# A change to a kernel

A Trainium2 kernel in raw Bass. Each change is traced through the code before it is run; then its result is given, and at the end why.

## The inputs

From the reference program:

~~~python
D_MODEL = 1024
BATCH = 1
SEQ = 1024
DEPTH = 1
DEC_BATCH = 1
DEC_SEQ = 32
PAST_LEN = 128
CHUNK = 64
HEAD_DIM = 64
D_CONV = D_MODEL // 2
CONV_W = 3
SWA_HEADS = 8
SWA_KV = 2
WINDOW = 128
DSA_HEADS = 8
DSA_KV = 2
TOPK_MAX = 256
IDX_HEADS = 4
IDX_DIM = 64
QBLK = 128
D_FF = 2816
FFN_CONV_W = 3
EPS = 1e-6
NEG = -1e30
SCALE = HEAD_DIM ** -0.5
IDX_SCALE = IDX_DIM ** -0.5
SPLIT_SIZES = [D_CONV, D_CONV, D_CONV,
               SWA_HEADS * HEAD_DIM, SWA_KV * HEAD_DIM, SWA_KV * HEAD_DIM,
               DSA_HEADS * HEAD_DIM, DSA_KV * HEAD_DIM, DSA_KV * HEAD_DIM,
               IDX_HEADS * IDX_DIM, IDX_DIM, IDX_HEADS,
               D_MODEL, D_MODEL, D_MODEL]
SPLIT_POINTS = [int(v) for v in np.cumsum(SPLIT_SIZES)[:-1]]
P_IN = int(sum(SPLIT_SIZES))
kernel_name = 'hybrid_streaming_encoder_step'
_drawn_inputs = setup_inputs
def setup_inputs(seed: int = 0) -> dict:
    key = jax.random.key(seed)
    ks = jax.random.split(key, 24)
    def nrm(k, shape, scale):
        return jax.random.normal(k, shape, jnp.float32) * scale
    swa_cache = min(WINDOW, PAST_LEN)
    return {
        'x_prompt': nrm(ks[0], (BATCH, SEQ, D_MODEL), 1.0),
        'x_sample': nrm(ks[1], (DEC_BATCH, DEC_SEQ, D_MODEL), 1.0),
        'state_conv_a': nrm(ks[2], (DEPTH, DEC_BATCH, CONV_W - 1, D_CONV), 0.5),
        'cache_swa_k': nrm(ks[3], (DEPTH, DEC_BATCH, swa_cache, SWA_KV, HEAD_DIM), 1.0),
        'cache_swa_v': nrm(ks[4], (DEPTH, DEC_BATCH, swa_cache, SWA_KV, HEAD_DIM), 1.0),
        'cache_dsa_k': nrm(ks[5], (DEPTH, DEC_BATCH, PAST_LEN, DSA_KV, HEAD_DIM), 1.0),
        'cache_dsa_v': nrm(ks[6], (DEPTH, DEC_BATCH, PAST_LEN, DSA_KV, HEAD_DIM), 1.0),
        'cache_idx_k': nrm(ks[7], (DEPTH, DEC_BATCH, PAST_LEN, IDX_DIM), 1.0),
        'state_ffn_conv': nrm(ks[8], (DEPTH, DEC_BATCH, FFN_CONV_W - 1, D_FF), 1.0),
        'norm_mix': 1.0 + nrm(ks[9], (DEPTH, D_MODEL), 0.1),
        'w_in': nrm(ks[10], (DEPTH, D_MODEL, P_IN), D_MODEL ** -0.5),
        'conv_a': nrm(ks[11], (DEPTH, CONV_W, D_CONV), 0.5),
        'w_a_out': nrm(ks[12], (DEPTH, D_CONV, D_MODEL), D_CONV ** -0.5),
        'attn_sinks': nrm(ks[13], (DEPTH, SWA_HEADS), 0.5),
        'w_swa_o': nrm(ks[14], (DEPTH, SWA_HEADS * HEAD_DIM, D_MODEL), (SWA_HEADS * HEAD_DIM) ** -0.5),
        'w_dsa_o': nrm(ks[15], (DEPTH, DSA_HEADS * HEAD_DIM, D_MODEL), (DSA_HEADS * HEAD_DIM) ** -0.5),
        'w_out': nrm(ks[16], (DEPTH, D_MODEL, D_MODEL), D_MODEL ** -0.5),
        'norm_ffn': 1.0 + nrm(ks[17], (DEPTH, D_MODEL), 0.1),
        'w_gate': nrm(ks[18], (DEPTH, D_MODEL, D_FF), D_MODEL ** -0.5),
        'w_up': nrm(ks[19], (DEPTH, D_MODEL, D_FF), D_MODEL ** -0.5),
        'conv_ffn': nrm(ks[20], (DEPTH, FFN_CONV_W, D_FF), 0.5),
        'w_down': nrm(ks[21], (DEPTH, D_FF, D_MODEL), D_FF ** -0.5),
        'norm_final': 1.0 + nrm(ks[22], (D_MODEL,), 0.1),
    }
def setup_inputs(seed=0):
    import zlib
    import numpy as np
    out = dict(_drawn_inputs(seed))
    spreads = {}
    factors = {'attn_sinks': 45.146}
    for name, (base, spread) in spreads.items():
        noise = np.random.default_rng([zlib.crc32(name.encode()), seed]).standard_normal(out[name].shape)
        drawn = base * np.exp(spread * noise) if base else spread * noise
        out[name] = __import__('jax').numpy.asarray(drawn.astype(out[name].dtype))
    for name, factor in factors.items():
        out[name] = (out[name] * factor).astype(out[name].dtype)
    return out
~~~

## The kernel

This version passes the check below. Parts that the changes do not touch are left out, as marked.

~~~python
from contextlib import ExitStack, contextmanager
import concourse.bass as bass
from concourse import mybir
ALU = mybir.AluOpType
ACT = mybir.ActivationFunctionType
F32 = mybir.dt.float32
F32R = mybir.dt.float32r
BF16 = mybir.dt.bfloat16
P = 128
D = 1024
KT = D // P
SEQ, DEC = 1024, 32
TOK = SEQ + DEC
BANK = 512
NB = 3
PIECE = TOK // NB
NT = SEQ // P
D_CONV = 512
CT = D_CONV // P
HD = 64
NH, NKV = 8, 2
NJ = NH // NKV
# ... lines 23 to 33 left out
C_AB, C_AC, C_AX = 0, 512, 1024
# ... lines 35 to 42 left out
J_WG = J_B + NJ + 2
J_GB = J_WG + KT - 2
J_C = J_GB + 2 * KT
J_SG = J_C + NJ + 2
J_BC = J_SG + NB * KT
J_WO = J_BC + KT
# ... lines 49 to 56 left out
V_NORM, V_CA, V_CF = 0, KT, KT + 3 * CT
V_NF = V_CF + 3 * FT
# ... lines 59 to 62 left out
N_COLS = N_CF + 4 * FT
# ... lines 64 to 71 left out
ROUNDS = ((0, 256), (256, 768), (768, TOK))
SPARSE_ORDER = (0, 1, 4, 5, 6, 7, 3, 2)
MM_US = 0.461e-3
def sparse_slots():
    places = [(-1, 0)]
    weights = [KT * 3 * ROUNDS[0][1] * MM_US]
    steps = [2] + [max((i + 2) // 2, 1) for i in range(NT) for _ in range(NKV * 2)]
    total = sum(3 * KT * KT * (b - a) * MM_US for a, b in ROUNDS) - weights[0]
# ... lines 80 to 86 stand in the diff
    for place, weight in zip(places, weights):
        due += weight
        tiles, ended = 0, None
        while at < len(costs) and ended is None and spent + costs[at][0] / 2 <= due:
            spent += costs[at][0]
            tiles += 1
            at += 1
            if at % KT == 0:
                ended = costs[at - 1][1]
        out[place] = (tiles, ended)
    last = places[-1]
    assert len(costs) - at <= KT, (len(costs), at)
    if at < len(costs):
        assert out[last][1] is None
        out[last] = (out[last][0] + len(costs) - at, costs[-1][1])
    return out
SPARSE_SLOTS = sparse_slots()
# ... lines 104 to 121 left out
        self.eng, self.sem, self.n, self.marked = eng, sem, 0, 0
# ... lines 123 to 126 left out
    def wait(self, mark=None):
# ... lines 128 to 136 left out
def build(nc, ins, outs):
    with ExitStack() as ctx:
        def sem(name):
            return ctx.enter_context(nc.semaphore(name))
        base = (nc.sbuf_base + 63) // 64 * 64
        UNIT = 4 * TOK
        def place(name, shape, dt, units, extra=0):
            return nc.alloc_sbuf_tensor_at(name, shape, dt, offset=base + int(units * UNIT) + extra)
# ... lines 145 to 165 left out
        Q_HI = place("q_hi", [P, NJ, TOK], F32R, 24)
        K_HI = place("k_hi", [P, TOK], F32R, 28)
        K_LO = place("k_lo", [P, TOK], F32R, 29)
# ... lines 169 to 174 stand in the diff
        MASK_T = place("key_mask_copy", [P, D], BF16, 38, 14336)
        GATE0 = place("gates_round0", [P, KT, ROUNDS[0][1]], F32, 34, 2 * SEL_COLS)
        GATES = place("gates_in_h", [P, 2 * KT, TOK], F32, 0)
        S_SB = place("idx_scores", [P, 2, D], F32, 38, 4608)
        KI_ROWS = place("idx_k_rows", [P, NT + 1, HD], F32, 38, 4608 + 8192)
# ... lines 180 to 185 left out
        U = place("conv_in", [P, TOK + 4], F32, 42, 2 * 4256)
        T3 = place("t3", [P, TOK + 4], F32, 42, 3 * 4256)
        QS2 = place("sample_idx_q", [P, 2, P], F32, 42, 8704 + 1664)
# ... lines 189 to 196 stand in the diff
        K_T = place("k_columns", [P, TOK], F32, 38)
        V_T = place("v_columns", [P, TOK], F32, 38, 8192)
# ... lines 199 to 203 left out
        KS = place("sample_k", [P, PAST + DEC], F32, 38, 32768)
# ... lines 205 to 211 left out
        def keep(name, cols, rows=P):
# ... lines 213 to 229 left out
        VC = keep("cache_v_rows", P)
        VS = keep("sample_v_rows", P)
# ... lines 232 to 237 left out
        PS = ctx.enter_context(nc.psum_tensor("ps", [P, 8, BANK], F32))
        raw_full = [sem("raw_full0"), sem("raw_full1")]
        hi_ready, lo_ready = sem("hi_ready"), sem("lo_ready")
# ... lines 241 to 258 left out
        probs = [sem("probs_ready0"), sem("probs_ready1")]
        piece_done, gate_out, merged = sem("piece_done"), sem("gate_out"), sem("merged")
# ... lines 261 to 267 stand in the diff
        ss_done, ss_var, ss_pow, ss_rstd, rb_done, rb_ready = (
            sem(n) for n in ("ss_done", "ss_var", "ss_pow", "ss_rstd", "rb_done", "rb_ready"))
# ... lines 270 to 280 left out
        w_b = ins["w_swa_o"][0].rearrange("(g j d) n -> g d j n", g=NKV, d=HD)
# ... lines 282 to 303 left out
        def group(k, rows=P):
# ... lines 305 to 309 left out
        def pairs(kind, first):
            x, q, o = first
            out = []
            for i in [NT] + list(range(NT)):
                sample = i == NT
                window = kind == "window"
                for g in range(1 if sample else NKV):
                    for half in range(1 if sample else 2):
# ... lines 318 to 334 left out
                        chunks = [list(range(a, min(a + size, blocks))) for a in range(0, blocks, size)]
# ... lines 336 to 342 left out
        WINDOW, _next = pairs("window", (0, 0, 0))
        SPARSE, _next = pairs("sparse", _next)
        for kind in (WINDOW, SPARSE):
            for r, pair in enumerate(kind):
                if pair["window"]:
                    pair["at"], pair["ahead"] = (0, 12288 // 4, 14336 // 4)[r % 3], 2
                elif pair["sample"] or pair["i"] < 5:
                    pair["at"], pair["ahead"] = 5120 // 4 * (r % 3), 2
                else:
                    pair["at"], pair["ahead"] = 8192 // 4 * ((r + 1) % 2), 1
                former = kind[max(r - (3 if pair["ahead"] == 2 else 2), 0)]
                pair["free"] = former["q"] + len(former["chunks"]) if r >= 3 else 0
        def front(ps, y):
            found = [p for z, p in enumerate(ps) if z - p["ahead"] == y]
            return found[0] if found else None
        def probs_of(pair, h):
            a = pair["at"] + h * pair["n"]
            return PR[:, a:a + pair["n"]]
        def scores_of(pair, h):
            if pair["window"] and not pair["sample"]:
                return PS[:, 2 * (pair["x"] % 2), h * 2 * P:h * 2 * P + pair["n"]]
# ... lines 364 to 374 stand in the diff
        R_IDX_C, R_IDX_W, R_IDX_K = 0, 1, 2
        R_B_C, R_B_V = 5, 7
# ... lines 377 to 382 left out
        def idx_steps(m):
            return [(c, t) for c, (job, t) in enumerate(SLOTS) if job == m]
# ... lines 385 to 387 left out
        def _(sp):
# ... lines 389 to 395 left out
            def small(dst, src, s):
                sp.dma_start(dst, src).then_inc(s, 16)
# ... lines 398 to 407 left out
            def load(k, dst_src):
                for dst, src in dst_src:
                    sp.dma_start(dst, src).then_inc(raw_full[k], 16)
            def plain(k, src, tiles=KT):
                half = tiles // 2
# ... lines 413 to 418 left out
            for m in range(3 * CT):
                t, at = m // 3, (C_AB, C_AC, C_AX)[m % 3]
# ... lines 421 to 471 left out
            sp.wait_ge(job_done, J_WO - 1)
            for i in range(0, NT, 2):
                src = ins["x_prompt"][0, i * P:(i + 2) * P, :].rearrange("(t p) d -> p t d", p=P)
                sp.dma_start(XR[:, i:i + 2, :], src).then_inc(xr_in[i // 2], 16)
            sp.dma_start(XR[0:DEC, NT, :], x_rows(NT)).then_inc(xr_in[NT // 2], 16)
# ... lines 477 to 498 left out
        def _(pool):
            step = Steps(pool, pool_step)
            def load(dst, src, s):
                pool.dma_start(dst, src).then_inc(s, 16)
# ... lines 503 to 507 left out
            def power(src, dst, ready, done, n):
                pool.wait_ge(ready, n)
                nc.gpsimd.tensor_tensor(dst, src[0], src[1], ALU.pow).then_inc(done, 1)
            def half(rows):
# ... lines 512 to 516 left out
            def split(n0, i, k):
                pool.wait_ge(hi_ready, n0 + 2 * i + k)
                nc.gpsimd.tensor_tensor(WLO[:, k, :, :], RAW[:, k, :, :], WHI[:, k, :, :].bitcast(F32),
                                        ALU.subtract).then_inc(lo_ready, 1)
            def gates(n0):
                with pool.Fori(0, KT) as j:
                    split(n0, j, 1)
                    split(n0, j + 1, 0)
            def kv(d):
                return d.rearrange("t g d -> t (g d)")
            for n in range(1, J_B + 1):
                split(0, n // 2, n % 2)
                if n == J_A + 8:
# ... lines 530 to 532 left out
                    pool.dma_start(outs[14][0, 0], KI_ROWS[0:DEC, NT, :]).then_inc(stored[0], 16)
            for n in range(J_B + 1, J_WG + 1):
                split(0, n // 2, n % 2)
                if n == J_B + 1:
# ... lines 537 to 541 left out
                    for src, o_s in ((KC, 10), (VC, 11)):
                        pool.dma_start(kv(outs[o_s][0, 0])[0:P - DEC, :], src[DEC:P, :]).then_inc(stored[1], 16)
            pool.wait_ge(rows_out, R_B_V + 3)
            for new, o_p, o_s in ((K_ROWS, 3, 10), (V_ROWS, 4, 11)):
                pool.dma_start(kv(outs[o_p][0, 0]), new[:, NT - 1, :]).then_inc(stored[1], 16)
                pool.dma_start(kv(outs[o_s][0, 0])[P - DEC:P, :], new[0:DEC, NT, :]).then_inc(stored[1], 16)
# ... lines 548 to 552 left out
            def late_gate(q):
# ... lines 554 to 556 left out
                gate = LATE[:, w % 2, p, :]
                step.mark(nc.gpsimd.tensor_tensor(gate, gate, acc, ALU.mult))
                step.wait()
# ... lines 560 to 565 stand in the diff
                    normalise(WINDOW[y + 1])
                if y == 0:
# ... lines 568 to 575 stand in the diff
                nc.gpsimd.tensor_tensor(acc, acc, tokens(T1[:, 0:TOK]), ALU.add).then_inc(merged, 1)
            split(J_GB, 0, 1)
            split(J_GB, 1, 0)
            with pool.Fori(1, KT) as j:
                split(J_GB, j, 1)
                add(j - 1)
                split(J_GB, j + 1, 0)
            add(KT - 1)
            pool.wait_ge(job_done, J_GB + 1)
# ... lines 585 to 587 left out
            for n in range(J_C + 1, J_SG + 1):
                split(0, n // 2, n % 2)
            pool.wait_ge(rows_out, R_C_V + 3)
            for new, o_p, o_s in ((K_ROWS, 5, 12), (V_ROWS, 6, 13)):
# ... lines 592 to 598 stand in the diff
                                    ss[0:96, 3, 0:1].broadcast_to([96, 11]), ALU.pow).then_inc(ss_pow, 1)
            pool.wait_ge(rb_ready, 3)
            at = 0
            for g, nf in enumerate(FFN_GROUPS):
                with pool.Fori(0, nf) as f:
                    pool.wait_ge(silu_done, f + (at + 1))
                    nc.gpsimd.tensor_tensor(T0[:, 0:TOK], T0[:, 0:TOK], T3[:, 0:TOK],
                                            ALU.mult).then_inc(silu_scaled, 1)
                at += nf
            power((ss[:, 1, 0:NT + 1], half(P).broadcast_to([P, NT + 1])), ss[:, 2, 0:NT + 1], y_var, y_pow, 1)
            pool.wait_ge(state_out, 1)
            rows = U[0:N_COLS, 0:P]
            for at, width, o_p, o_s in ((N_CA, CT, 2, 9), (N_CF, FT, 8, 15)):
                for s, o in ((0, o_p), (1, o_s)):
                    a = at + 2 * s * width
                    pool.dma_start(tile_rows(outs[o][0, 0]), rows[a:a + 2 * width, :]).then_inc(states_out, 16)
# ... lines 615 to 619 left out
        def _(pe):
# ... lines 621 to 704 left out
            def gates(n0, hi, lo, ready, count):
                with pe.Fori(0, KT) as j:
                    project(n0, j, 0, H_HI, H_LO)
                    pe.wait_ge(ready, count)
                    project(n0, j, 1, hi, lo, tiles=CT)
# ... lines 710 to 782 left out
            def qk(pair, h):
# ... lines 784 to 788 left out
                if pair["sample"]:
                    pe.wait_ge(staged, 5 if pair["window"] else 7)
                    rows = slice(HD * h, HD * (h + 1))
                    last = nc.tensor.matmul(scores_of(pair, h), QS[rows, :], KS[rows, :], start=True, stop=True)
                else:
                    rows = slice(HD * pair["g"], HD * (pair["g"] + 1))
                    j, at = 2 * pair["half"] + h, pair["i"] * P
# ... lines 796 to 803 left out
            def pt(pair, c):
# ... lines 805 to 810 left out
                for at, b in enumerate(pair["chunks"][c]):
                    rows = DEC if pair["sample"] and b == 1 else P
                    for h in range(2):
                        last = h == 1 and b == pair["chunks"][c][-1]
                        transpose(PS[0:rows, 4 + q % 2, (2 * at + h) * P:(2 * at + h + 1) * P],
                                  probs_of(pair, h)[:, b * P:b * P + rows], pt_done if last else None)
            def pv(pair, c):
                q, g = pair["q"] + c, pair["g"]
                pe.wait_ge(pt_hi, q + 1)
                pe.wait_ge(pt_lo, q + 1)
# ... lines 821 to 827 stand in the diff
                        v, rows = (VC[:, :], P) if b == 0 else (VS[0:DEC, :], DEC)
                        for h in range(NKV):
                            last = nc.tensor.matmul(PS[:, sums_bank(pair, h), 0:P], v, PT_S[0:rows, q % 2, h * P:(h + 1) * P],
                                                    start=b == 0, stop=b == 1)
# ... lines 832 to 843 stand in the diff
                    qk(pair, 0)
                    qk(pair, 1)
                fill(EARLY_UNITS[1])
                for y, pair in enumerate(ps):
# ... lines 848 to 854 left out
                    if y > 0:
                        pv(ps[y - 1], len(ps[y - 1]["chunks"]) - 1)
                    for c in range(1, len(pair["chunks"])):
# ... lines 858 to 862 left out
            def attend_sparse(ps):
# ... lines 864 to 866 left out
                for y, pair in enumerate(ps):
# ... lines 868 to 872 left out
                    for c in range(len(pair["chunks"])):
# ... lines 874 to 877 left out
                        elif y > 0:
                            pv(ps[y - 1], len(ps[y - 1]["chunks"]) - 1)
# ... lines 880 to 883 left out
                pv(last, len(last["chunks"]) - 1)
                pe.wait_ge(masked, 2 * (last["x"] + 1))
# ... lines 886 to 895 stand in the diff
                def run():
                    pe.wait_ge(xr_in[i // 2], 16)
# ... lines 898 to 903 left out
            project(J_WO, 0, 0, M_HI, M_LO, ready=(m_lo, 0), order=SPARSE_ORDER, between={t: x_tile(t - 5) for t in (5, 6, 7)})
            project(J_WO, 0, 1, M_HI, M_LO, between={t: x_tile(t + 3) for t in range(6)})
            with pe.Fori(1, KT // 2) as i:
                for k in range(2):
                    project(J_WO, i, k, M_HI, M_LO)
# ... lines 909 to 955 left out
        def _(act):
            def copy(out, in_):
                return nc.scalar.activation(out, in_, ACT.Copy)
            def split(n0, i, k):
                act.wait_ge(raw_full[k], 32 * (n0 // 2 + i + k))
                if not (isinstance(i, int) and n0 + 2 * i + k <= 2):
                    act.wait_ge(job_done, n0 + 2 * i + k - 2)
                copy(WHI[:, k, :, :], RAW[:, k, :, :]).then_inc(hi_ready, 1)
# ... lines 964 to 967 left out
            def h_high(i):
                r = rows_of(i)
                act.wait_ge(h_t, i + 1)
                src = PS[:, 2 * (i % 3):2 * (i % 3) + 2, :].rearrange("p b (j t) -> p (b j) t", t=P)
                copy(H_HI[:, :, i * P:i * P + r], src[:, :, 0:r]).then_inc(h_hi, 1)
# ... lines 973 to 987 left out
            copy(VEC[:, VEC_ROWS:VEC_ROWS + S_ROWS], PS[:, 6, P:P + S_ROWS]).then_inc(tables_ready, 1)
            split(0, 0, 1)
            for n in range(1, J_A):
# ... lines 991 to 993 left out
                if n < 3:
                    for p0 in (0, HD):
                        rows = slice(p0, p0 + HD)
# ... lines 997 to 1004 left out
            def idx_relus(m):
# ... lines 1006 to 1012 left out
                for c, _ in idx_steps(m):
# ... lines 1014 to 1018 left out
                    src = PS[:, 6:8, :].rearrange("p b n -> p (b n)")[:, 0:n]
                    nc.scalar.activation(S_SB[:, c % 2, 0:n], src, ACT.Relu).then_inc(idx_relu, 1)
# ... lines 1021 to 1027 left out
            def a_high(t):
                act.wait_ge(a_sum, t + 1)
                apart(act)
                copy(tile_at(A_HI, t), tokens(T1[:, 0:TOK])).then_inc(a_hi, 1)
            for m in range(3 * CT):
# ... lines 1033 to 1038 left out
                if m % 3 == 0:
                    act.wait_ge(a_lo, t + 1)
                    copy(tokens(T0[:, 0:TOK]), group(k)).then_inc(taken[k], 1)
                elif m % 3 == 1:
                    copy(tokens(T1[:, 0:TOK]), group(k)).then_inc(taken[k], 1)
# ... lines 1044 to 1046 left out
            nc.scalar.activation(tokens(T0[:, 0:TOK]), group(0), ACT.Tanh, scale=0.5).then_inc(taken[0], 1)
            for n in range(J_GA + 1, J_B):
                following(0, n // 2, n % 2)
                if J_GA + 1 < n < J_B - 1:
                    done(0, n // 2, n % 2)
                    copy(tile_at(MACC, n - J_GA - 1), group(n % 2)).then_inc(taken[n % 2], 1)
            done(J_B - 2, 0, 1)
            act.wait_ge(taken[1], evicted(J_GA + 1))
            nc.scalar.activation(tokens(T0[:, 0:TOK]), group(1), ACT.Tanh, scale=0.5).then_inc(gate_out, 1)
            def late_gate(q):
# ... lines 1057 to 1065 left out
                nc.scalar.activation(LATE[:, w % 2, p, :], piece_bank(q), ACT.Tanh, scale=0.5).then_inc(gate_out, 1)
                if p == NB - 1 and w < len(LATE_GATES) - 1:
                    split(J_WG, w // 2 + 1, w % 2)
            def sparse_gates(y, c):
                ended = SPARSE_SLOTS[y, c][1]
# ... lines 1071 to 1078 left out
                nc.scalar.activation(out, fit(PS[:, 6, 0:b - a]), ACT.Tanh, scale=0.5).then_inc(taken[n % 2], 1)
                split(0, n // 2 + 1, n % 2)
            def gates(n0):
                with act.Fori(0, KT) as j:
                    following(n0, j, 0)
                    done(n0, j, 0)
                    act.wait_ge(taken[1], n0 // 2 + j)
                    nc.scalar.activation(tokens(T0[:, 0:TOK]), group(0), ACT.Tanh, scale=0.5).then_inc(taken[0], 1)
                    following(n0, j, 1)
            def attention_jobs(n0, side, r_c, k_tiles):
# ... lines 1089 to 1093 left out
                copy(tokens(K_HI[:, :]), group(0)).then_inc(q_hi, 1)
                following(n0, 0, 1)
                done(n0, 0, 1)
                copy(tokens(V_T[:, :]), group(1)).then_inc(taken[1], 1)
                for m in range(NJ):
                    i, k = 1 + m // 2, m % 2
                    following(n0, i, k)
                    if m == 0:
                        act.wait_ge(rows_t, r_c + 1)
                        copy(KS[:, 0:PAST], PS[:, 6 + r_c % 2, 0:PAST]).then_inc(rows_out, 1)
# ... lines 1104 to 1108 left out
                    copy(tokens(Q_HI[:, m, :]), group(k)).then_inc(q_hi, 1)
            def rows_from(dst, tiles, r, side):
                for m, (a, b) in enumerate(tiles):
                    act.wait_ge(rows_t, r + m + 1)
                    bank = 6 + (r + m) % 2
                    if b - a == 2:
                        copy(dst[:, a, :], PS[:, bank, 0:P])
                        copy(dst[0:DEC, a + 1, :], PS[0:DEC, bank, P:2 * P]).then_inc(rows_out, 1)
                        continue
# ... lines 1118 to 1124 stand in the diff
                    copy(dst[0:n, a:b, :], src).then_inc(rows_out, 1)
            def exp(pair, h):
                x, ub = pair["x"], pair["ub"]
                act.wait_ge(negated, 2 * x + (2 if pair["window"] else h + 1))
# ... lines 1129 to 1131 left out
                if h == 1 and pair["window"]:
                    act.wait_ge(sink_shift, x + 1)
                    nc.scalar.activation(stat[:, ub, 4, :], stat[:, ub, 3, :], ACT.Exp).then_inc(sink_exp, 1)
            def normalise(pair, h):
                act.wait_ge(inverse, 2 * pair["x"] + h + 1)
                p = probs_of(pair, h)
                nc.scalar.activation(p, p, ACT.Copy, scale=stat[:, pair["ub"], 5, h:h + 1]).then_inc(probs[h], 1)
            def pt_high(pair, c):
                q = pair["q"] + c
                act.wait_ge(pt_done, q + 1)
                if q >= 2:
                    act.wait_ge(pv_done, q - 1)
                if pair["sample"]:
                    rows = DEC if c == 1 else P
                    copy(PT_S[0:rows, q % 2, 0:P], PS[0:rows, 4 + q % 2, 0:P]).then_inc(pt_hi, 1)
# ... lines 1147 to 1157 stand in the diff
                    exp(pair, 0)
                    exp(pair, 1)
                normalise(ps[0], 1)
                for y, pair in enumerate(ps):
# ... lines 1162 to 1167 left out
                        exp(ahead, 0)
                    for c in range(1, len(pair["chunks"])):
# ... lines 1170 to 1181 stand in the diff
                sparse_gates(-1, 0)
                for pair in ps[0:2]:
# ... lines 1184 to 1186 left out
                for y, pair in enumerate(ps):
                    ahead, count = front(ps, y), len(pair["chunks"])
                    after = ps[y + 1] if y + 1 < len(ps) else None
                    sparse_gates(y, 0)
                    for c in range(max(count, 4)):
                        if c < count:
                            pt_high(pair, c)
                            sparse_gates(y, c + 1)
# ... lines 1195 to 1205 stand in the diff
            gates(J_GB)
            attention_jobs(J_C, 2, R_C_C, TRIPLES)
            attend_sparse(SPARSE)
# ... lines 1209 to 1213 left out
            for m in range(KT):
                n = J_BC + m
                if m > 0:
                    merged_high(m - 1)
                if n + 2 <= J_WO:
# ... lines 1219 to 1221 left out
            act.wait_ge(taken[(J_WO - 1) % 2], evicted(J_WO - 1))
            following(J_WO, 0, 0)
            for i in range(NT + 1):
                r = rows_of(i)
                act.wait_ge(xr_t, i + 1)
                src = PS[:, 6:8, :].rearrange("p b (j t) -> p (b j) t", t=P)
                copy(X2[:, :, i * P:i * P + r], src[:, :, 0:r]).then_inc(xr_out, 1)
            def residual(i, k):
                j = 2 * i + k
                act.wait_ge(taken[k], J_WO // 2 + i + k)
                apart(act)
                nc.scalar.activation(tile_at(G_HI, j), tile_at(X2, j), ACT.Copy,
                                     scale=vec_at(j, V_NORM)).then_inc(g_hi, 1)
# ... lines 1235 to 1244 left out
            def ffn(g, f, f0):
# ... lines 1246 to 1255 left out
                copy(tile_at(F_HI, f), tokens(T0[:, 0:TOK])).then_inc(f_hi, 1)
            f0 = 0
            for g, nf in enumerate(FFN_GROUPS):
# ... lines 1259 to 1263 left out
                count = KT // 2
# ... lines 1265 to 1269 left out
            def final(i, k):
# ... lines 1271 to 1273 left out
                nc.scalar.activation(tile_at(XG, j), tile_at(X2, j), ACT.Copy,
                                     scale=vec_at(j, V_NF)).then_inc(y_columns, 1)
# ... lines 1276 to 1287 left out
            copy(U[0:N_COLS, 0:P], PS[0:N_COLS, 6, 0:P]).then_inc(state_out, 1)
            act.wait_ge(y_rstd, 1)
            for i in range(0, NT + 1, 2):
                r = rows_of(i)
                act.wait_ge(y_t, i + 1)
                nc.scalar.activation(Y[0:r, i, :],
                                     PS[0:r, 2 * (i % 3):2 * (i % 3) + 2, :].rearrange("p b n -> p (b n)"),
                                     ACT.Copy, scale=ss[0:r, 2, i:i + 1]).then_inc(y_ready[0], 1)
        @block.vector
        def _(dve):
            step = Steps(dve, vector_step)
            V_ = nc.vector
            def split(n0, i, k):
                dve.wait_ge(hi_ready, n0 + 2 * i + k)
                V_.tensor_tensor(WLO[:, k, :, :], RAW[:, k, :, :], WHI[:, k, :, :].bitcast(F32),
                                 ALU.subtract).then_inc(lo_ready, 1)
# ... lines 1304 to 1328 left out
            def h_low(i):
                r = rows_of(i)
                dve.wait_ge(h_hi, i + 1)
                src = PS[:, 2 * (i % 3):2 * (i % 3) + 2, :].rearrange("p b (j t) -> p (b j) t", t=P)[:, :, 0:r]
# ... lines 1333 to 1366 left out
            for n in range(1, J_A):
# ... lines 1368 to 1375 left out
                for p0 in (0, HD):
                    rows, other = slice(p0, p0 + HD), slice(HD - p0, 2 * HD - p0)
# ... lines 1378 to 1380 left out
                at = SEQ - 2 * PIECE
# ... lines 1382 to 1424 left out
            def to_mask(i):
# ... lines 1426 to 1433 left out
                copy = MASK_T[:, 0:(i + 1) * P]
# ... lines 1435 to 1465 left out
            for m in range(3 * CT):
# ... lines 1467 to 1483 left out
                V_.tensor_tensor(tile_at(A_LO, t), tokens(T1[:, 0:TOK]),
                                 tile_at(A_HI, t).bitcast(F32), ALU.subtract).then_inc(a_lo, 1)
            def gates(n0, before=(), later=()):
                with dve.Fori(0, KT) as j:
                    with step.loop(j, KT, 2 * sum(rounds for _, rounds in (*before, *later))):
                        if before:
                            select(*before)
                        if later:
                            select(*later)
                        done(n0, j, 1)
                        dve.wait_ge(taken[0], n0 // 2 + j)
                        dve.wait_ge(merged, j + len(LATE_GATES) * (NB - 1))
                        V_.scalar_tensor_tensor(tokens(T1[:, 0:TOK]), tokens(T0[:, 0:TOK]), 1.0, group(1), ALU.add,
                                                ALU.mult).then_inc(taken[1], 1)
            def sparse_merge():
                def low(m):
                    dve.wait_ge(m_hi, m + 1)
                    j = SPARSE_ORDER[m]
                    V_.scalar_tensor_tensor(tile_at(M_LO, j), tokens(merge_at(m)), 0.5,
                                            tile_at(M_HI, j).bitcast(F32), ALU.mult, ALU.subtract).then_inc(m_lo, 1)
                for m, j in enumerate(SPARSE_ORDER):
                    n = J_BC + m
                    done(0, n // 2, n % 2)
                    if m == 0:
                        for k in range(2):
                            dve.wait_ge(taken[k], evicted(J_BC - 2 + k))
# ... lines 1510 to 1519 left out
                    V_.tensor_tensor(tokens(merge_at(m)), tile_at(MACC, j), tokens(T1[:, 0:TOK]),
                                     ALU.add).then_inc(sum_ready, 1)
# ... lines 1522 to 1524 left out
            def attention_jobs(n0, side, r_v, *work):
                heads = (NJ + 1) * (side - 1)
                def low(n, out, high):
                    dve.wait_ge(q_hi, heads + n + 1)
                    V_.tensor_tensor(out, group(k), high.bitcast(F32), ALU.subtract).then_inc(taken[k], 1)
                for m in range(NJ + 2):
                    k = m % 2
                    if m == 2:
                        dve.wait_ge(rows_out, (R_B_C if side == 1 else R_C_C) + 1)
                        V_.tensor_copy(KS[:, PAST:PAST + DEC], K_T[:, SEQ:TOK]).then_inc(staged, 1)
                    if m == 4:
# ... lines 1536 to 1543 stand in the diff
                        to_mask(SEL[2])
                    if m == 0:
                        low(0, tokens(K_LO[:, :]), tokens(K_HI[:, :]))
# ... lines 1547 to 1550 left out
                V_.tensor_tensor(QS[:, :].rearrange("p (j t) -> p j t", t=DEC),
                                 Q_HI[:, :, SEQ:TOK].bitcast(F32), Q_LO[:, :, SEQ:TOK].bitcast(F32),
                                 ALU.add).then_inc(staged, 1)
            def mask_max(pair, h):
                x, ub, n, window = pair["x"], pair["ub"], pair["n"], pair["window"]
                dve.wait_ge(s_done, 2 * x + (2 if window else h + 1))
# ... lines 1557 to 1580 left out
            def window_step(ahead, after, pair):
# ... lines 1582 to 1601 left out
                if ahead:
                    dve.wait_ge(negated, 2 * x + 2)
                    V_.tensor_tensor(stat[:, ub, 3, :], stat[:, ub, 1, :], ahead["sinks"],
                                     ALU.add).then_inc(sink_shift, 1)
            def pt_low(pair, c):
                q = pair["q"] + c
                if pair["sample"]:
                    rows = DEC if c == 1 else P
                    dve.wait_ge(pt_hi, q + 1)
                    V_.tensor_copy(PT_S[0:rows, q % 2, P:2 * P], PS[0:rows, 4 + q % 2, P:2 * P]).then_inc(pt_lo, 1)
                else:
                    n = 2 * P * len(pair["chunks"][c])
                    dve.wait_ge(pt_hi, q + 1)
# ... lines 1615 to 1625 stand in the diff
                    if window:
                        window_step(pair, None, None)
# ... lines 1628 to 1630 left out
                if window:
# ... lines 1632 to 1635 left out
                for y, pair in enumerate(ps):
                    ahead, count = front(ps, y), len(pair["chunks"])
# ... lines 1638 to 1688 left out
            dve.wait_ge(lo_ready, J_WO)
# ... lines 1690 to 1692 left out
            def residual(i, k):
                    j = 2 * i + k
                    done(J_WO, i, k)
                    V_.tensor_tensor(tile_at(X2, j), group(k), tile_at(X2, j), ALU.add).then_inc(taken[k], 1)
                    dve.wait_ge(taken[k], J_WO // 2 + i + k)
                    dve.wait_ge(g_hi, j + 1)
                    V_.scalar_tensor_tensor(tile_at(G_LO, j), tile_at(X2, j), vec_at(j, V_NORM),
                                            tile_at(G_HI, j).bitcast(F32), ALU.mult,
                                            ALU.subtract).then_inc(g_lo, 1)
                    dve.wait_ge(res_sq, j + 1)
                    dve.wait_ge(ssq_sum, j + 1)
                    V_.tensor_tensor(T0[:, 0:TOK], T0[:, 0:TOK], T1[:, 0:TOK], ALU.add).then_inc(ssq_sum, 1)
# ... lines 1705 to 1710 left out
            def second_norm():
                dve.wait_ge(ss_done, 1)
                V_.tensor_scalar(ss[0:96, 1, 0:11], PS[0:96, 6, 0:11], 1.0 / D, EPS,
                                 ALU.mult, ALU.add).then_inc(ss_var, 1)
# ... lines 1715 to 1791 left out
def kernel(**inputs):
# ... lines 1793 to 1798 left out
    for name in _INS:
        a = _np.ascontiguousarray(inputs[name])
        arrays[f"in_{name}"] = a
        ins[name] = nc.dram_tensor(f"in_{name}", a.shape, _mybir.dt.from_np(a.dtype), kind="ExternalInput").ap()
# ... lines 1803 to 1807 left out
~~~

## The check

Each version is built for the chip and then run in the instruction-level simulator with its race detector on. The run must end, and the outputs must be finite and agree with the reference within bounds. A version can fail by a data race, a semaphore race, a deadlock, NaN or inf, wrong values, a read of memory that it has not written, or a refusal by the build. The simulator fills memory that was never written with NaN and refuses most reads of bytes that still belong to an earlier tile.

## Change 1, to the kernel above

~~~diff
--- before.py
+++ after.py
@@ -80,7 +80,9 @@
     for y, count in enumerate(steps):
         for c in range(count + 1):
             places.append((y, c))
-            weights.append(total / len(steps) / (count + 1))
+            weights.append((0.7 if count == 1 else 0.0) if c == 0 else (1.2, 1.2, 1.1, 0.95)[count - 1])
+    scale = total / sum(weights[1:])
+    weights[1:] = [w * scale for w in weights[1:]]
     costs = [(3 * (b - a) * MM_US, q) for r, (a, b) in enumerate(ROUNDS)
              for q in range(KT * r, KT * r + KT) for t in range(KT)]
     out, at, spent, due = {}, 0, 0.0, 0.0
@@ -169,6 +171,7 @@
         Q_LO = place("q_lo", [P, NJ, TOK], F32R, 30)
         O_HI = place("attn_hi", [P, NJ, TOK], F32R, 24)
         O_LO = place("attn_lo", [P, NJ, TOK], F32R, 30)
+        O_SUM = place("attn_sum", [P, NJ, TOK], F32, 30)
         G_LO = place("h2_lo", [P, KT, TOK], F32R, 24)
         MASK = place("key_mask", [P, SEL_COLS], F32, 34)
         MASK16 = place("key_mask_16", [P, SEL_COLS], BF16, 34)
@@ -189,8 +192,7 @@
         WS = place("sample_idx_w", [IDXH, P], F32, 42, 8704 + 2688)
         KSI = place("sample_idx_keys", [P, PAST + DEC], F32, 42, 8704)
         KCI = place("cache_idx_k_rows", [P, P], F32, 42, 8704 + 640)
-        V_HI = place("v_hi", [P, NT, P], F32R, 38)
-        V_LO = place("v_lo", [P, NT, P], F32R, 38, 4 * NT * P)
+        V_PARTS = place("v_parts", [P, NT, NKV * P], F32R, 38)
         PT_HI = place("probs_t_hi", [P, 2, BANK], F32R, 38, 8192)
         PT_LO = place("probs_t_lo", [P, 2, BANK], F32R, 38, 8192 + 4096)
         PT_S = place("probs_t_sample", [P, 2, BANK], F32, 38, 8192)
@@ -261,7 +263,7 @@
         masks_out = sem("masks_out")
         pt_done, pt_hi, pt_lo, pv_done = sem("pt_done"), sem("pt_hi"), sem("pt_lo"), sem("pv_done")
         v_hi, v_lo = sem("v_hi"), sem("v_lo")
-        o_hi, o_lo = sem("o_hi"), sem("o_lo")
+        o_part, o_sum, o_hi, o_lo = sem("o_part"), sem("o_sum"), sem("o_hi"), sem("o_lo")
         xr_in = [sem(f"xr_in{k}") for k in range(NT // 2 + 1)]
         xr_t, xr_out = sem("xr_t"), sem("xr_out")
         g_hi, g_lo, res_sq, ssq_sum = sem("g_hi"), sem("g_lo"), sem("res_sq"), sem("ssq_sum")
@@ -364,11 +366,17 @@
             return PS[:, 2 * h:2 * h + 2, :].rearrange("p b n -> p (b n)")[:, 0:pair["n"]]
         def sums_bank(pair, g):
             return 6 + g if pair["window"] else 3 if pair["sample"] and g == 1 else 7
-        def attn_sums(pair, g):
-            rows, n = slice(HD * g, HD * (g + 1)), DEC if pair["sample"] else P
-            at = pair["i"] * P
-            return (PS[rows, sums_bank(pair, g), 0:NJ * n].rearrange("p (j t) -> p j t", j=NJ),
-                    O_HI[rows, :, at:at + n], O_LO[rows, :, at:at + n])
+        def value_parts(a, b, high):
+            parts = V_PARTS[:, a:b, :].rearrange("p t (q d) -> p t q d", d=HD)
+            return parts[:, :, 0:4:3, :] if high else parts[:, :, 1:3, :]
+        def attn_rows(buf, pair, g):
+            n = DEC if pair["sample"] else P
+            return buf[HD * g:HD * (g + 1), :, pair["i"] * P:pair["i"] * P + n]
+        def attn_bank(pair, g, rows_of_group):
+            r, n = HD * rows_of_group, DEC if pair["sample"] else P
+            return PS[r:r + HD, sums_bank(pair, g), 0:NJ * n].rearrange("p (j t) -> p j t", j=NJ)
+        def parts_before(pair):
+            return pair["o"] if pair["window"] else pair["o"] - 1
         def groups_of(pair):
             return range(NKV) if pair["sample"] else [pair["g"]]
         X_BATCHES = [(0, 2), (2, 4), (4, 6), (6, NT + 1)]
@@ -560,6 +568,12 @@
                 nc.gpsimd.tensor_tensor(acc, acc, gate, ALU.add).then_inc(taken[w % 2] if p == NB - 1 else merged, 1)
                 if p == NB - 1 and w < len(LATE_GATES) - 1:
                     split(J_WG, w // 2 + 1, w % 2)
+            def output(pair):
+                if pair["sample"] or pair["half"] == 1 and pair["g"] == NKV - 1:
+                    at = slice(pair["i"] * P, pair["i"] * P + (DEC if pair["sample"] else P))
+                    pool.wait_ge(o_hi, pair["o"] + 1)
+                    nc.gpsimd.tensor_tensor(O_LO[:, :, at], O_SUM[:, :, at], O_HI[:, :, at].bitcast(F32),
+                                            ALU.subtract).then_inc(o_lo, 1)
             normalise(WINDOW[0])
             for y in range(len(WINDOW)):
                 if y + 1 < len(WINDOW):
@@ -568,8 +582,12 @@
                     split(J_WG, 0, 1)
                 for q in pieces_of(y - 1) if y > 0 else ():
                     late_gate(q)
+                if y > 2:
+                    output(WINDOW[y - 3])
             for q in pieces_of(len(WINDOW) - 1):
                 late_gate(q)
+            for pair in WINDOW[-3:]:
+                output(pair)
             def add(j):
                 pool.wait_ge(taken[1], J_GB // 2 + j + 1)
                 acc = tile_at(MACC, j)
@@ -592,7 +610,21 @@
                 out = kv(outs[o_p][0, 0]).rearrange("(t p) d -> p t d", p=P)
                 pool.dma_start(out, new[:, 0:NT, :]).then_inc(stored[2], 16)
                 pool.dma_start(kv(outs[o_s][0, 0]), new[0:DEC, NT, :]).then_inc(stored[2], 16)
-            for n in range(J_SG + 1, J_WO + 1):
+            def sparse_split(y, c):
+                ended = SPARSE_SLOTS[y, c][1]
+                if ended is not None:
+                    n = J_SG + ended + 2
+                    split(0, n // 2, n % 2)
+            split(J_SG, 0, 1)
+            sparse_split(-1, 0)
+            for y, pair in enumerate(SPARSE):
+                for c in range(len(pair["chunks"]) + 1):
+                    sparse_split(y, c)
+                if y > 1:
+                    output(SPARSE[y - 2])
+            for pair in SPARSE[-2:]:
+                output(pair)
+            for n in range(J_BC + 2, J_WO + 1):
                 split(0, n // 2, n % 2)
             pool.wait_ge(ss_var, 1)
             nc.gpsimd.tensor_tensor(ss[0:96, 2, 0:11], ss[0:96, 1, 0:11],
@@ -821,7 +853,7 @@
                 if c == 0 and pair["half"] == 0:
                     before = pair["o"] - (1 if pair["sample"] or (pair["i"], g) == (0, 0) or not pair["window"] else 2)
                     if before >= 0:
-                        pe.wait_ge(o_lo, before + 1)
+                        pe.wait_ge(o_sum, before + 1)
                 blocks = len(pair["chunks"]) * (1 if pair["sample"] else 2)
                 for at, b in enumerate(pair["chunks"][c]):
                     if pair["sample"]:
@@ -832,12 +864,12 @@
                         continue
                     key = pair["first"] + b
                     end = b == pair["chunks"][-1][-1]
-                    for v, p in ((V_HI, PT_HI), (V_HI, PT_LO), (V_LO, PT_HI)):
+                    for p in (PT_HI, PT_LO):
                         last = nc.tensor.matmul(PS[:, sums_bank(pair, g),
                                                    2 * P * pair["half"]:2 * P * (pair["half"] + 1)],
-                                                v[:, key, :], p[:, q % 2, 2 * P * at:2 * P * (at + 1)],
-                                                start=b == 0 and v is V_HI and p is PT_HI,
-                                                stop=end and v is V_LO)
+                                                V_PARTS[:, key, g * P:(g + 1) * P],
+                                                p[:, q % 2, 2 * P * at:2 * P * (at + 1)],
+                                                start=b == 0 and p is PT_HI, stop=end and p is PT_LO)
                 last.then_inc(pv_done, 1)
             def attend_window(ps):
                 for pair in ps[0:2]:
@@ -886,10 +918,10 @@
             attention_jobs(J_B, 1, R_B_C, K_LAST)
             attend_window(WINDOW)
             pe.wait_ge(gate_out, 1 + len(LATE_GATES) * NB)
-            gates(J_GB, O_HI, O_LO, o_lo, WINDOW[-1]["o"] + 1)
+            gates(J_GB, O_HI, O_LO, o_lo, NT + 1)
             attention_jobs(J_C, 2, R_C_C, TRIPLES)
             attend_sparse(SPARSE)
-            pe.wait_ge(o_lo, SPARSE[-1]["o"] + 1)
+            pe.wait_ge(o_lo, 2 * (NT + 1))
             for n in range(J_BC, J_WO):
                 project(0, n // 2, n % 2, O_HI, O_LO, tiles=CT, pieces=ROUNDS)
             def x_tile(i):
@@ -1118,7 +1150,7 @@
                     n = rows_of(a)
                     src = PS[0:n, bank, 0:(b - a) * P].rearrange("p (t d) -> p t d", d=P)
                     if dst is V_ROWS and n == P:
-                        copy(V_HI[:, a:b, :], src).then_inc(v_hi, 1)
+                        copy(value_parts(a, b, True), src.rearrange("p t (g d) -> p t g d", g=NKV)).then_inc(v_hi, 1)
                         act.wait_ge(v_lo, 2 * (side - 1) + m + 1)
                     elif dst is V_ROWS:
                         copy(VS[0:n, :], src[:, 0, :])
@@ -1147,11 +1179,15 @@
                 else:
                     n = 2 * P * len(pair["chunks"][c])
                     copy(PT_HI[:, q % 2, 0:n], PS[:, 4 + q % 2, 0:n]).then_inc(pt_hi, 1)
+            def low_share(pair):
+                if not pair["sample"]:
+                    g = pair["g"]
+                    act.wait_ge(pv_done, pair["q"] + len(pair["chunks"]))
+                    copy(attn_rows(O_SUM, pair, g), attn_bank(pair, g, 1 - g)).then_inc(o_part, 1)
             def output(pair):
-                act.wait_ge(pv_done, pair["q"] + len(pair["chunks"]))
+                act.wait_ge(o_sum, pair["o"] + 1)
                 for g in groups_of(pair):
-                    src, high, _ = attn_sums(pair, g)
-                    last = copy(high, src)
+                    last = copy(attn_rows(O_HI, pair, g), attn_rows(O_SUM, pair, g))
                 last.then_inc(o_hi, 1)
             def attend_window(ps):
                 for pair in ps[0:2]:
@@ -1170,12 +1206,15 @@
                         pt_high(pair, c)
                     if ahead:
                         exp(ahead, 1)
+                    if y > 1 and ps[y - 2]["last"]:
+                        output(ps[y - 2])
                     if y > 0 and ps[y - 1]["last"]:
-                        output(ps[y - 1])
+                        low_share(ps[y - 1])
                     if y == 0:
                         split(J_WG, 0, 1)
                     for q in pieces_of(y):
                         late_gate(q)
+                low_share(ps[-1])
                 output(ps[-1])
             def attend_sparse(ps):
                 split(J_SG, 0, 1)
@@ -1195,11 +1234,14 @@
                         if c == 0 and after and after["ahead"] == 2:
                             normalise(after, 1)
                         if c == 0 and y > 0 and ps[y - 1]["last"]:
-                            output(ps[y - 1])
+                            low_share(ps[y - 1])
                         if c < 2 and ahead:
                             exp(ahead, c)
                         if c == 2 and after and after["ahead"] == 1:
                             normalise(after, 1)
+                    if y > 0 and ps[y - 1]["last"]:
+                        output(ps[y - 1])
+                low_share(ps[-1])
                 output(ps[-1])
             attention_jobs(J_B, 1, R_B_C, K_LAST)
             attend_window(WINDOW)
@@ -1536,8 +1578,8 @@
                         for y, (a, b) in enumerate(TRIPLES[:2]):
                             dve.wait_ge(v_hi, 2 * (side - 1) + y + 1)
                             src = PS[:, 6 + (r_v + y) % 2, 0:(b - a) * P].rearrange("p (t d) -> p t d", d=P)
-                            V_.tensor_tensor(V_LO[:, a:b, :], src, V_HI[:, a:b, :].bitcast(F32),
-                                             ALU.subtract).then_inc(v_lo, 1)
+                            V_.tensor_tensor(value_parts(a, b, False), src.rearrange("p t (g d) -> p t g d", g=NKV),
+                                             value_parts(a, b, True).bitcast(F32), ALU.subtract).then_inc(v_lo, 1)
                     if m <= NJ:
                         select(*(work[m] if isinstance(work[0][0], tuple) and len(work) > 1 else work[0]))
                     elif side == 2:
@@ -1615,11 +1657,15 @@
                     V_.tensor_tensor(PT_LO[:, q % 2, 0:n], PS[:, 4 + q % 2, 0:n],
                                      PT_HI[:, q % 2, 0:n].bitcast(F32), ALU.subtract).then_inc(pt_lo, 1)
             def output(pair):
-                dve.wait_ge(o_hi, pair["o"] + 1)
-                for g in groups_of(pair):
-                    src, high, out = attn_sums(pair, g)
-                    last = V_.tensor_tensor(out, src, high.bitcast(F32), ALU.subtract)
-                last.then_inc(o_lo, 1)
+                if pair["sample"]:
+                    dve.wait_ge(pv_done, pair["q"] + len(pair["chunks"]))
+                    for g in range(NKV):
+                        last = V_.tensor_copy(attn_rows(O_SUM, pair, g), attn_bank(pair, g, g))
+                else:
+                    g, out = pair["g"], attn_rows(O_SUM, pair, pair["g"])
+                    dve.wait_ge(o_part, parts_before(pair))
+                    last = V_.tensor_tensor(out, attn_bank(pair, g, g), out, ALU.add)
+                last.then_inc(o_sum, 1)
             def attend(ps):
                 window = ps[0]["window"]
                 for pair in ps[0:2]:
~~~

### Trace

**Step 1. The hunks.**
1. `sparse_slots`: new weights, rescaled; moves `SPARSE_SLOTS`.
2. `O_SUM` (F32) placed at unit 30, the bytes of `O_LO` and `Q_LO`.
3. `V_PARTS` [P, 8, 256] F32R replaces `V_HI`/`V_LO` at unit 38.
4. Semaphores `o_part`, `o_sum`.
5. Helpers `value_parts`, `attn_rows`, `attn_bank`, `parts_before`; `attn_sums` removed.
6. Pool `output` writes `O_LO`, increments `o_lo`; called in the window loop and its tail.
7. Pool splits interleaved with sparse outputs.
8. PE `pv` waits on `o_sum` instead of `o_lo`; two matmuls with `V_PARTS`.
9. PE `o_lo` counts 9 and 18.
10. ACT V-high copy into `V_PARTS`.
11. ACT `low_share`, new `output`, new call order.
12. DVE V-low into `V_PARTS`; DVE `output` adds into `O_SUM`.

**Step 2. Layout and values.** `V_PARTS` is 8 × 256 × 4 = 8192 bytes and ends where `PT_HI` starts. The four 64-wide parts are hi g0 (0), lo g0 (1), lo g1 (2), hi g1 (3): `0:4:3` gives 0 and 3, `1:3` gives 1 and 2. For g = 0 the stationary columns 0:128 put the high product on PSUM rows 0:64 and the low on 64:128; for g = 1 the low on 0:64 and the high on 64:128. `attn_bank(pair, g, g)` is the high, `attn_bank(pair, g, 1 - g)` the low. The sum is (hi + lo)·(PT_HI + PT_LO), the right value. `start`/`stop` per half follow the same b positions as before.

**Step 3. The `o` numbering.** The lines that set `o` and `last` are left out. The printed waits constrain them: the old waits are `pair["o"] + 1` on counters raised once per `last` pair, so o is 0 for the window sample and 1 to 16 for (i, g), then 17 for the sparse sample and 18 to 33. `o_sum` and `o_hi` are raised once per such pair, so `o + 1` still fits them.

**Step 4. `o_part` counts.** `low_share` increments only for non-sample pairs. Window: pair o = 1 makes `o_part` 1, and DVE waits `parts_before` = 1; o = 16 gives 16. Sparse: o = 18 makes 17, DVE waits 18 − 1 = 17; o = 33 gives 32. The counts agree, so DVE's read of the bank follows ACT's read and ACT's write of `O_SUM`. The DVE sample branch waits on `pv_done` itself, and ACT no longer reads that bank.

**Step 5. `o_lo` counts.** Pool increments for the sample and for half 1, g 1 of each i: 1 + 8 = 9 per kind, matching `NT + 1` and `2 * (NT + 1)`. The pool wait `o_hi >= o + 1` for g 1 also covers g 0, since ACT increments in order and the Trainium skill's "PSUM — Partial Sum Buffer" page gives ScalarE a strict FIFO queue. The in-place `O_LO = O_SUM − O_HI` has equal input and output ranges, all on partitions 0:128.

**Step 6. Operand legality.** ACT copies PSUM rows 64:128 to SBUF rows 0:64 (g = 0) and the reverse for g = 1. It has one input and both starts are quadrant-aligned. On whether ScalarE may shift partitions between input and output the Trainium skill does not say; no refusal can be shown from the printed lines. The DVE add has one PSUM input and one SBUF input on the same rows. Pool touches SBUF only. ACT and DVE write plain F32 through `O_SUM` into bytes that `Q_LO` and `O_LO` type as F32R; the last writer before PE reads `O_LO` is pool, under the F32R name.

**Step 7. Bank reuse.** Window pair o waits `o_sum >= o − 1` (before = o − 2), the previous user of bank 6 + g; sparse waits `o_sum >= o`. `o_sum` follows DVE's read, which follows ACT's. The bank is free at that point.

**Step 8. `O_SUM` over `Q_LO`.** `low_share` writes rows of g, all four j, columns of tile i. These `Q_LO` bytes are read by `qk` of the same (i, g), halves 0 and 1, both issued before this pair's `pv`. The wait on `pv_done` covers them, as matmuls complete in program order per the Trainium skill's "TensorE: Matmul & The Clock Gate". Pool's write over all rows comes after `o_hi` of g 1, which follows both groups' `pv`.

**Step 9. ACT window order.** `WINDOW` has 1 + 32 = 33 pairs; indices 0, 2, 4, …, 32 are `last`. In trip y the code runs `output(ps[y - 2])` for y > 1 and `low_share(ps[y - 1])`. Trip 2 outputs pair 0, trip 3 shares pair 2, trip 4 outputs pair 2, trip 31 shares pair 30, trip 32 outputs pair 30. The tail shares and outputs pair 32. Every `last` pair is covered once; pair 31 is not `last`. `o_hi` reaches 17.

**Step 10. Window cycles.** Could ACT block on `o_sum` while DVE needs ACT? DVE's `output(k)` needs `low_share(k)` from ACT trip k + 1; ACT waits for `o_sum` only in trip k + 2, near its end. DVE's call position is left out; it formerly waited on `o_hi`, raised at the point where `o_part` is now raised, so DVE's own wait is met at the same place. The new edge is ACT waiting on DVE one trip later. Pool waits for `o_hi` of pair y − 3 in trip y, produced in ACT trip y − 1, after pool has issued `normalise(WINDOW[y + 1])` and late gates of y − 1. ACT trip y − 1 needs from pool only work of trips up to y − 1 or so, which is already issued. No cycle shows.

**Step 11. Sparse order.** ACT shares pair y − 1 at c = 0 of trip y and waits `o_sum` after the c loop of trip y. DVE must issue `output(y − 1)` before anything that needs ACT trip y + 1. PE's `pv` of pair y, chunk 0, half 0 needs `o_sum` of y − 1 and is issued by the start of trip y + 1, which DVE's passing order already had to satisfy. The exact DVE lines are left out. Pool: split J_SG + 1, then n = J_SG + ended + 2 for ended 0 to 23, up to J_BC + 1, then J_BC + 2 onward; the sequence is unbroken. ACT's `split(0, n // 2 + 1, n % 2)` is job n + 2 at the same slots, so pool's `hi_ready` waits follow ACT's order. Pool's `output(y − 2)` in trip y needs ACT trip y − 1. Pool's splits of trip y + 1 are therefore delayed only by earlier ACT work.

**Step 12. Slot weights.** The total is preserved by `scale`. `count` is at most 4, inside the tuple. A zero weight leaves `due` unchanged and gives few or no tiles. The last slots are heavier than before; `len(costs) - at <= KT` should hold, and `out[last][1] is None` fails only if a job ends at the last slot with tiles remaining. With due equal to the total there, that needs a lag of a whole job, which slots of about four round-2 tiles do not build. How PE treats a zero-tile slot is left out.

**Step 13. Weighing.** Counts, aliasing and bank reuse close on printed waits. The riskiest new access is `low_share` writing `O_SUM` over `Q_LO` and DVE reading it back, closed by `act.wait_ge(pv_done, …)` and `dve.wait_ge(o_part, parts_before(pair))`. Remaining risk lies in left-out DVE order, shifted slots and the partition-shifting copy. The forecast is a pass.

Verdict before the run: it passes the check (chance of passing: 66 in 100).

### Result

The version passed the check. It also gave the right result on a Trainium2 chip.

## Why change 1 passed

A near version failed with a data race:

~~~text
RaceCondition: Serialization hazard (Pool instruction with Q7 core 4 reading SBUF partitions 64-79 then Pool instruction with Q7 core 0 reading SBUF partitions 64-79): the earlier instruction is Pool instruction #69 and engine Pool is only synchronized with Pool instructions through #67 when the current instruction issues; two Q7 cores both reading, or both writing, the same 16 SBUF partitions at the same time can corrupt data and hang the Pool engine (seen on trn2 hardware). Make the Pool engine wait for the earlier instruction's completion before it issues the current one.
Earlier instruction:
[cut]
~~~

From that version to this one (the hunks that bear on the fault; 3 others are left out):

~~~diff
--- before.py
+++ after.py
@@ -570,9 +570,9 @@
                     split(J_WG, w // 2 + 1, w % 2)
             def output(pair):
-                pool.wait_ge(o_hi, pair["o"] + 1)
-                for g in groups_of(pair):
-                    last = nc.gpsimd.tensor_tensor(attn_rows(O_LO, pair, g), attn_rows(O_SUM, pair, g),
-                                                   attn_rows(O_HI, pair, g).bitcast(F32), ALU.subtract)
-                last.then_inc(o_lo, 1)
+                if pair["sample"] or pair["half"] == 1 and pair["g"] == NKV - 1:
+                    at = slice(pair["i"] * P, pair["i"] * P + (DEC if pair["sample"] else P))
+                    pool.wait_ge(o_hi, pair["o"] + 1)
+                    nc.gpsimd.tensor_tensor(O_LO[:, :, at], O_SUM[:, :, at], O_HI[:, :, at].bitcast(F32),
+                                            ALU.subtract).then_inc(o_lo, 1)
             normalise(WINDOW[0])
             for y in range(len(WINDOW)):
~~~

The most fragile new instruction is the Pool subtraction in `output`. It holds because it is issued once per token tile, over all 128 partitions from start 0: `O_LO[:, :, at], O_SUM[:, :, at], O_HI[:, :, at]`. The guard `pair["sample"] or pair["half"] == 1 and pair["g"] == NKV - 1` gives 1 + 8 = 9 increments per attention kind, matching `NT + 1` and `2 * (NT + 1)` = 18. The wait `o_hi >= pair["o"] + 1` on the last group follows both groups' ACT copies.

The near version used `attn_rows(..., g)`, which for g = 1 starts at partition 64. Q7 cores are counted from the operand's start partition, so core 0 read partitions 64-79. A start-0 instruction gives those partitions to core 4. The deciding rule comes from the message: two cores reading the same 16 partitions unsynchronized can corrupt data and hang Pool on trn2. The Trainium skill's "GPSIMD Engine Reference" adds that consecutive Pool instructions are no barrier between cores. The message names only #69 as the earlier instruction, with Pool synchronized through #67. The later one has core 0 on partitions 64-79, so it starts at partition 64; among the printed Pool compute lines only the g = 1 subtraction does, and the diff removes it. The earlier one is likely a full-partition window-loop instruction such as one of `late_gate`.

The trace in hindsight. The forecast was right, but the trace never examined the risk that the near version exposes. Step 5 noted the Pool operands lie "all on partitions 0:128", the fact that protects them, yet tested it only for in-place overlap, not for Q7 core assignment against neighbouring Pool instructions; step 13 ranked `low_share` as riskiest instead. Steps 4, 5 and 7 carried the counts and bank reuse. Step 12 has a false number: the last slots hold 0.95 / 93.6 of the total, about 2.3 round-2 tiles, not about four. Step 7 overstates the window rule: pair (0, 0) has before = o − 1 and waits `o_sum >= o`, and the sample pair has no such wait. Neither changes the verdict. Step 3 inferred `o` from left-out lines; steps 10, 11 and 12 rested on left-out DVE and PE order and an estimate of the assert. The run settles these, and the chip result shows step 6's partition-shifting ACT copy worked here.

To carry over. When a change adds a Pool compute instruction, check its operands' start partition against the Pool instructions still in flight before it. Where both read, or both write, overlapping partition ranges, a start other than theirs puts a different Q7 core on the same 16 partitions and needs a wait or an explicit drain between them.
